# A change to a kernel

A Trainium2 kernel in raw Bass for eight cores. Each change is traced through the code before it is run; then its result is given, and at the end why.

## The inputs

From the reference program:

~~~python
D_MODEL = 1024
BATCH = 1
SEQ = 2048
DEPTH = 1
GRID_W = 64
CTX_LEN = 256
N_HEADS = 8
HEAD_DIM = 64
D_ATTN = N_HEADS * HEAD_DIM
D_HYENA = 512
HYENA_ORDER = 2
FILTER_HIDDEN = 64
POS_BANDS = 16
POS_FEATS = 1 + 2 * POS_BANDS
DECAY_TARGET = 1e-2
DECAY_FAST_PCT = 0.3
DECAY_SLOW_PCT = 1.5
D_FF = 2816
CONV_WIDTH = 3
WIN_ROWS = 8
WIN_COLS = 16
ROPE_BASE = 10000.0
RMS_EPS = 1e-6
N_BRANCHES = 2
N_MOD = 6
D_IN = 3 * D_ATTN + (HYENA_ORDER + 1) * D_HYENA + N_BRANCHES * D_MODEL
kernel_name = 'hybrid_na_hyena_convffn_dit_block'
~~~

The reference program's inputs, by name, type and shape, before any split over the cores:

~~~text
x: float32 [1, 2048, 1024]
c: float32 [1, 1024]
ctx: float32 [1, 256, 1024]
c_ctx: float32 [1024]
w_mod: float32 [1, 1024, 6144]
b_mod: float32 [1, 6144]
norm_mix_pre: float32 [1, 1024]
norm_mix_post: float32 [1, 1024]
norm_ffn_pre: float32 [1, 1024]
norm_ffn_post: float32 [1, 1024]
w_in: float32 [1, 1024, 5120]
b_in: float32 [1, 5120]
na_rpb: float32 [1, 8, 15, 31]
hy_conv_w: float32 [1, 3, 1536]
hy_conv_b: float32 [1, 1536]
hy_filt_w1: float32 [1, 33, 64]
hy_filt_b1: float32 [1, 64]
hy_filt_w2: float32 [1, 64, 64]
hy_filt_b2: float32 [1, 64]
hy_filt_w3: float32 [1, 64, 1024]
hy_filt_b3: float32 [1, 1024]
hy_sin_freq: float32 [1, 2, 64]
hy_decay: float32 [1, 2, 512]
hy_skip: float32 [1, 512]
w_o_na: float32 [1, 512, 1024]
w_o_hy: float32 [1, 512, 1024]
w_out: float32 [1, 1024, 1024]
ffn_w_up: float32 [1, 1024, 5632]
ffn_conv_w: float32 [1, 3, 5632]
ffn_conv_b: float32 [1, 5632]
ffn_w_down: float32 [1, 2816, 1024]
~~~

## The kernel

This version passes the check below. Parts that the changes do not touch are left out, as marked.

~~~python
from contextlib import ExitStack
import concourse.bass as bass
import numpy as np
from concourse import mybir
F32 = mybir.dt.float32
F32R = mybir.dt.float32r
ALU = mybir.AluOpType
ACT = mybir.ActivationFunctionType
AX = mybir.AxisListType
ds = bass.ds
P = 128
BANK = 512
CORES = 8
D_MODEL, SEQ, CTX = 1024, 2048, 256
KD = D_MODEL // P
N_HEADS, HEAD_DIM, GRID_W = 8, 64, 64
ROWS = SEQ // GRID_W
D_ATTN, D_HYENA, D_FF = 512, 512, 2816
KH = D_HYENA // P
# ... lines 20 to 26 left out
REACH = OWN + 4
SLOTS, OWN_SLOT = 13, 5
WIN = SLOTS * GRID_W
HALF_WIN = WIN // 2
# ... lines 31 to 34 left out
CXT = CTX // P
WT = (WIN - GRID_W) // P
KEY_TILES = CXT + WT + 1
Q0, K0, V0, U0, X00, GATE0, IN_CHUNKS = 0, 4, 8, 12, 20, 24, 40
# ... lines 39 to 42 left out
BLOCKS = SEQ // BLK
HALVES = BLOCKS + 1
# ... lines 45 to 63 left out
def scope(nc, ctx, tag):
    sems = []
    def sb(name, shape, dt=F32):
        return ctx.enter_context(nc.sbuf_tensor(f"{tag}_{name}", shape, dt))
    def ps(name, shape):
        return ctx.enter_context(nc.psum_tensor(f"{tag}_{name}", shape, F32))
    def sem(name):
        s = ctx.enter_context(nc.semaphore(f"{tag}_{name}"))
        sems.append(s)
        return s
    sb.tag = tag
# ... lines 75 to 88 left out
def setup_phase(nc, core):
    d = core.d
    with ExitStack() as ctx:
        sb, ps, sem, sems = scope(nc, ctx, "setup")
# ... lines 93 to 101 left out
def filter_phase(nc, core):
    d, vec, col = core.d, core.vec, core.norm_col
    half, quarter = SEQ, SEQ // 2
# ... lines 105 to 112 left out
    GROUPS, PER = MOD1 * P // BANK, BANK // P
    WM, XL, KABS, LAG, SQ = 4, 3, 4, 3, 4
    with ExitStack() as ctx:
        sb, ps, sem, sems = scope(nc, ctx, "filt")
        z, w1, w2 = sb("z", [2 * FEATS, half]), sb("w1", [2 * FEATS, P]), sb("w2", [P, P])
        w3 = sb("w3", [P, 2 * D_HYENA])
        sines = sb("sines", [P, 2, half])
        hid = sb("hid", [P, 4])
        decay = sb("decay", [P, 2, D_HYENA])
# ... lines 122 to 124 left out
        h1, h2, turns = (core.u[:, 1 + n, 0:half] for n in range(3))
# ... lines 126 to 128 left out
        dec = sb("dec", [P, 4, D_HYENA])
        kc = sb("kc", [P, 2, 2, D_HYENA])
        kabs = sb("kabs", [P, KABS, D_HYENA])
        ksel = sb("ksel", [P, 2, D_HYENA])
        knext = sb("knext", [1, D_HYENA])
        ksum = sb("ksum", [P, D_HYENA])
        sq, xsum = sb("sq", [P, SQ, BANK]), sb("xsum", [P, BANK])
        xl = sb("xl", [P, XL, WIN + CTX])
        rs, diag = sb("rs", [P, PER]), core.diag_first
        ps_h = ps("ps_h", [P, half])
# ... lines 139 to 141 left out
        x_in = [sem(f"x_in{h}") for h in range(2)]
# ... lines 143 to 162 left out
        block_ctx = ExitStack()
        block = block_ctx.enter_context(nc.Block())
        @block.sync
        def _(sp):
# ... lines 167 to 177 left out
            def load_local(k):
                if k >= XL:
                    sp.wait_ge(xl_used, k - XL + 1)
                sp.dma_start(xl[:, k % XL, 0:WIN], d["xw"][k]).then_inc(xl_in[k % XL], 16)
                sp.dma_start(xl[:, k % XL, WIN:], d["ctx"][k]).then_inc(xl_in[k % XL], 16)
            def load_tokens(g):
                for h in range(2):
                    half_k = slice(KD // 2 * h, KD // 2 * h + KD // 2)
                    sp.dma_start(core.x_group[:, g, half_k, :], d["x"][half_k, :, ds(BANK * g, BANK)].rearrange("k p t -> p k t")).then_inc(x_in[h], 16)
# ... lines 187 to 201 left out
            for h in range(2):
                sp.wait_ge(x_in[h], 16)
# ... lines 204 to 207 left out
            for c in range(FIRST):
                sp.dma_start(core.first_weights(c), d["w_in"][U0 + c]).then_inc(next_x, 16)
            for h in range(2):
                sp.wait_ge(x_in[h], 32)
# ... lines 212 to 229 left out
        def _(pe):
# ... lines 231 to 248 left out
            def tile(n):
# ... lines 250 to 258 left out
                nc.tensor.matmul(ps_h[:, ds(BANK * (n % 4), BANK)], sines[:, s, ds(P * t, P)], w3[:, ds(D_HYENA * s, D_HYENA)],
# ... lines 260 to 268 left out
            def local_squares(k):
                pe.wait_ge(xl_sq, k + 1)
                for row, lo, n in ((0, 0, HALF_WIN), (32, HALF_WIN, HALF_WIN), (64, WIN, CTX)):
# ... lines 272 to 299 left out
        def _(act):
            def square(k):
                if k % (KD // 2) == 0:
                    act.wait_ge(x_in[k // (KD // 2)], 16)
# ... lines 304 to 341 left out
            def magnitudes(n):
# ... lines 343 to 345 left out
                nc.scalar.activation(kabs[:, n % KABS, :], kc[:, n // 2 % 2, n % 2, :], ACT.Abs).then_inc(kabs_done, 1)
            def store(t):
                if t < 2:
                    for s in range(2):
                        act.wait_ge(kc_done, 2 * t + s + 1)
                        act.dma_start(d["kc"][BLOCKS * (1 - s), t], kc[:, t % 2, s, :]).then_inc(kc_stored[t % 2], 16)
                    return
                act.wait_ge(sel_done, t - 1)
                act.dma_start(d["kc"][t // 2, t % 2], ksel[:, t % 2, :]).then_inc(kc_stored[t % 2], 16)
# ... lines 355 to 379 left out
        def _(dve):
# ... lines 381 to 415 left out
            for t in range(N_T):
                r, b = t // 2, t % 2
                for s in range(2):
# ... lines 419 to 438 left out
                    nc.vector.tensor_tensor(kc[:, b, s, :], ps_h[:, ds(BANK * (n % 4), BANK)], dec[:, n % 4, :], ALU.mult).then_inc(kc_done, 1)
# ... lines 440 to 443 left out
                nc.vector.tensor_scalar(ksel[:, b, :], kc[:, b, 0, :], sel0(r), None, ALU.mult).then_inc(part, 1)
                if t == 2:
                    nc.vector.tensor_scalar(knext[:, :], kc[0:1, b, 0, :], sel1(r)[0:1, :], None, ALU.mult).then_inc(part, 1)
                dve.wait_ge(part, t if t > 2 else 2)
                if t == 2:
                    nc.vector.scalar_tensor_tensor(knext[:, :], kc[0:1, b, 1, :], sel0(r)[0:1, :], knext[:, :], ALU.mult, ALU.add)
                nc.vector.scalar_tensor_tensor(ksel[:, b, :], kc[:, b, 1, :], sel1(r), ksel[:, b, :], ALU.mult, ALU.add).then_inc(sel_done, 1)
            dve.wait_ge(xl_used, KD)
            nc.vector.tensor_scalar(core.rs[0:64, 0:HALF_WIN], ps_n[0:64, 0:HALF_WIN], RMS_EPS, None, ALU.add)
            nc.vector.tensor_scalar(core.rs[64:96, 0:CTX], ps_n[64:96, 0:CTX], RMS_EPS, None, ALU.add).then_inc(eps_added, 1)
# ... lines 454 to 465 left out
def hyena_input_phase(nc, core):
    d, vec, u, x_group = core.d, core.vec, core.u, core.x_group
    CHUNKS = 2 * KH
    GROUPS, PER = SEQ // BANK, BANK // P
    SLOTS_X, BANKS, OUTER = 14, 6, 2
    SQ_AT, MEAN_AT, SPREAD_AT = (0, 1, 2, 3), 4, 5
    with ExitStack() as ctx:
        sb, ps, sem, sems = scope(nc, ctx, "hyin")
        act_hi, act_lo = sb("act_hi", [P, SLOTS_X, BANK], F32R), sb("act_lo", [P, SLOTS_X, BANK], F32R)
        ring = Ring(nc, sb, sem, CHUNKS, FIRST)
# ... lines 476 to 481 left out
        x_in = [[sem(f"x_in{g}_{k}") for k in range(KD)] for g in range(2, GROUPS)]
# ... lines 483 to 485 left out
        mm_done, centre, carried, conv_step, conv_done, u_done, padded, own_step, own_rs_done = (
            sem(n) for n in ("mm_done", "centre", "carried", "conv_step", "conv_done", "u_done", "padded", "own_step", "own_rs_done"))
        block_ctx = ExitStack()
# ... lines 489 to 505 left out
        def _(sp):
            for g in range(2, GROUPS):
                for k in range(KD):
                    sp.wait_ge(act_lo_done, KD * (g - 2) + k + 1)
                    sp.dma_start(x_group[:, g % 2, k, :], d["x"][k][:, ds(BANK * g, BANK)]).then_inc(x_in[g - 2][k], 16)
        @block.gpsimd
        def _(pool):
            pool.memset(all_ones[:, :], 1.0).then_inc(ones_set, 1)
            for c in range(FIRST):
                ring.split_lo(pool, c, core.first_weights(c))
# ... lines 516 to 567 left out
        def _(act):
# ... lines 569 to 573 left out
            def square(g, k):
                if g >= 2:
                    act.wait_ge(x_in[g - 2][k], 16)
# ... lines 577 to 586 left out
            ring.split_hi(act, 0, core.first_weights(0))
            for k in range(KD):
                high(0, k)
                if k + 1 < FIRST:
                    ring.split_hi(act, k + 1, core.first_weights(k + 1))
# ... lines 592 to 613 left out
        def _(dve):
# ... lines 615 to 628 left out
            made, last_of = [0], {}
            def own_tokens(q, g):
                own = core.u_own[:, q, :]
                for j in range(2 * g - 1 if g else 0, 2 * g + 1):
                    part, mine = u[:, q, ds(BLK * j, LOCAL)], core.corec[:, OWN_BLK + j:OWN_BLK + j + 1]
                    if j == 0:
                        nc.vector.tensor_scalar(own, part, mine, None, ALU.mult).then_inc(own_step, 1)
                    else:
                        dve.wait_ge(own_step, last_of[q])
                        nc.vector.scalar_tensor_tensor(own, part, mine, own, ALU.mult, ALU.add).then_inc(own_step, 1)
                    made[0] += 1
                    last_of[q] = made[0]
# ... lines 641 to 696 left out
                    dve.wait_ge(spread, g + 2)
                    for k in range(KD):
                        scale(g + 1, k)
                    for k in range(KD):
                        low(g + 1, k)
            nc.vector.reciprocal(core.rs[:, :], core.rs[:, :]).then_inc(own_rs_done, 1)
            dve.wait_ge(own_rs_done, 1)
        block_ctx.close()
        clear(nc, sems)
def hyena_phase(nc, core):
    d, vec, u = core.d, core.vec, core.u
    W2 = 2 * D_HYENA
    PAIRS = 2
    NQ = REACH
    WQ, QB = 2, 2
    columns = [("x0", n) for n in range(KH)] + [("gate", n) for n in range(2 * KD)]
    with ExitStack() as ctx:
        sb, ps, sem, sems = scope(nc, ctx, "hy")
# ... lines 715 to 724 stand in the diff
        prod = sb("prod", [P, 2, 4, W2])
        total = sb("total", [P, FT, D_HYENA])
        corr = sb("corr", [BLOCKS, D_HYENA])
        u_own = core.u_own
        x_own, w_own = sb("x_own", [P, KD, NQ]), sb("w_own", [P, WQ, KD, P])
        pick, col = sb("pick", [P, 2, P]), sb("col", [P, 3, KD])
        own = ps("own", [P, QB, BANK])
        flip = ps("flip", [P, 2, D_HYENA])
        sums = ps("sums", [P, PAIRS, 2, BANK])
        dft_in, const_in, ends_in = sem("dft_in"), sem("const_in"), sem("ends_in")
        kc_in = [sem(f"kc_in{b}") for b in range(3)]
        flipped, ut_done, spec_mm, even_out, spec_done, k_step, prods, pool_prods, summed = (
            sem(n) for n in ("flipped", "ut_done", "spec_mm", "even_out", "spec_done", "k_step", "prods", "pool_prods", "summed"))
        last_summed = sem("last_summed")
        firsts, firsts_out, corr_step, inv_mm, scaled, y_done = (
            sem(n) for n in ("firsts", "firsts_out", "corr_step", "inv_mm", "scaled", "y_done"))
        own_step = sem("own_step")
# ... lines 742 to 747 stand in the diff
        work = [("half", 0)] + [w for i in range(1, HALVES) for w in (("half", i), ("block", BLOCKS - i))]
        made = {w: n + 1 for n, w in enumerate(work)}
        def columns_after(n):
            return range(n - 1, len(columns)) if n == len(work) - 1 else range(0)
        def columns_between(n):
            return range(max(n - 2 - (n == 3), 0), n - 1) if n > 2 else range(0)
        def by_pool(i):
            return i // 2
        def by_vector(i):
            return 4 * i - by_pool(i)
        @block.sync
        def _(sp):
            def load_columns(j):
                kind, m = columns[j]
                if j >= WQ:
                    sp.wait_ge(own_mm, j - WQ + 1)
                sp.dma_start(w_own[:, j % WQ, :, :], d["w_in"][(X00 if kind == "x0" else GATE0) + m]).then_inc(w_own_in[j % WQ], 16)
            sp.dma_start(dft[:, :, :, :], d["dft"]).then_inc(dft_in, 16)
            for i in range(2):
                sp.dma_start(kc[:, i, :, :], d["kc"][i].rearrange("s p c -> p s c")).then_inc(kc_in[i], 16)
            sp.dma_start(x_own[:, :, :], d["xw"][:, :, ds(REACH_AT, NQ)].rearrange("k p t -> p k t")).then_inc(own_in, 16)
            sp.dma_start(kc[:, 2, :, :], d["kc"][2].rearrange("s p c -> p s c")).then_inc(kc_in[2], 16)
            for j in range(WQ):
                load_columns(j)
            sp.dma_start(idft[:, :, :], d["idft"]).then_inc(const_in, 16)
            sp.dma_start(last_one[:, :], d["last_one"]).then_inc(const_in, 16)
            for j in range(BLOCKS):
                sp.dma_start(ends[j:j + 1, 0, :], d["kc"][BLOCKS - 1 - j, 0, 0:1, :]).then_inc(ends_in, 16)
                sp.dma_start(ends[j:j + 1, 1, :], d["kc"][BLOCKS + 1 - j, 0, 0:1, :] if j else d["kc_next"]).then_inc(ends_in, 16)
            for n, (kind, i) in enumerate(work):
                if kind == "half" and i + 3 < HALVES:
                    sp.wait_ge(spec_mm, 2 * (n + 1))
                    sp.dma_start(kc[:, i % 3, :, :], d["kc"][i + 3].rearrange("s p c -> p s c")).then_inc(kc_in[i % 3], 16)
# ... lines 781 to 786 stand in the diff
                for r in range(2):
                    m = 2 * n + r
                    if r:
                        for j in columns_between(n):
                            if j == QB - 1:
                                pe.wait_ge(own_scaled, KD)
                            project(j)
                    if m >= PAIRS:
                        before, odd = divmod(m - PAIRS, 2)
                        if odd:
                            pe.wait_ge(spec_done, 2 * before + 2)
                        else:
                            pe.wait_ge(even_out, before + 1)
                    for part in range(2):
                        last = nc.tensor.matmul(sums[:, m % PAIRS, part, :], dft[:, r, part, :], src[:, r, :], start=True, stop=True)
                    last.then_inc(spec_mm, 1)
            def project(j):
                pe.wait_ge(w_own_in[j % WQ], 16 * (j // WQ) + 16)
# ... lines 805 to 814 left out
            pe.wait_ge(pick_in, 16)
            near = HALF_WIN - REACH_AT
            nc.tensor.matmul(own[:, QB - 1, 0:near], pick[:, 0, :], core.rs[:, ds(REACH_AT, near)], start=True, stop=True)
            nc.tensor.matmul(own[:, QB - 1, near:NQ], pick[:, 1, :], core.rs[:, 0:NQ - near], start=True, stop=True).then_inc(spread, 1)
            pe.wait_ge(dft_in, 16)
            for n, (kind, i) in enumerate(work):
                if kind == "half":
                    if i:
                        for s in range(2):
# ... lines 824 to 830 left out
                            last.then_inc(flipped, 1)
                    pe.wait_ge(kc_in[i % 3], 16 * (i // 3) + 16)
                    spectrum(n, kc[:, i % 3, :, :])
# ... lines 834 to 843 left out
            for half, at in enumerate(halves):
                if half == 0:
# ... lines 846 to 848 left out
                for q in range(KH):
                    for f in at:
                        last = nc.tensor.matmul(out(q), total[:, f, ds(P * q, P)], idft[:, f, :], start=(f == 0), stop=(f == FT - 1))
                    if half:
# ... lines 853 to 858 left out
        def _(act):
            def own_columns(j):
                kind, m = columns[j]
                act.wait_ge(own_mm, j + 1)
                if kind == "x0":
# ... lines 864 to 868 left out
            act.dma_start(pick[:, :, :], d["pick"][:, 0:2, :]).then_inc(pick_in, 16)
            act.wait_ge(firsts, 1)
            nc.scalar.activation(corr[:, :], flip[0:BLOCKS, 0, :], ACT.Copy).then_inc(firsts_out, 1)
            for n, (kind, i) in enumerate(work):
                if kind == "half" and i:
                    for s in range(2):
                        act.wait_ge(flipped, 2 * (i - 1) + s + 1)
                        if i > 2:
                            act.wait_ge(spec_mm, 2 * made["block", BLOCKS - i + 2])
                        nc.scalar.activation(ut[:, i % 2, s, :], flip[:, s, :], ACT.Copy).then_inc(ut_done, 1)
                act.wait_ge(spec_mm, 2 * n + 1)
# ... lines 880 to 890 left out
        def _(dve):
# ... lines 892 to 894 left out
            def spectrum(n, dst):
                odd = sums[:, (2 * n + 1) % PAIRS, :, :]
                dve.wait_ge(even_out, n + 1)
                dve.wait_ge(spec_mm, 2 * n + 2)
# ... lines 899 to 904 left out
            for n, j in enumerate(range(BLOCKS - 3, BLOCKS)):
                for q in range(KH):
                    if n:
                        dve.wait_ge(own_step, KH * (n - 1) + q + 1)
                    nc.vector.scalar_tensor_tensor(u_own[:, q, :], u[:, q, ds(BLK * j, LOCAL)], core.corec[:, OWN_BLK + j:OWN_BLK + j + 1], u_own[:, q, :],
                                                   ALU.mult, ALU.add).then_inc(own_step, 1)
            spectrum(0, spec_d[:, 0, :, :])
            for i in range(1, HALVES):
# ... lines 913 to 915 left out
                spectrum(made["half", i] - 1, hi)
                dve.wait_ge(spec_done, 2 * made["half", i])
# ... lines 918 to 935 left out
                spectrum(made["block", BLOCKS - i] - 1, us)
                dve.wait_ge(k_step, 2 * i)
                dve.wait_ge(spec_done, 2 * made["block", BLOCKS - i])
# ... lines 939 to 949 left out
            dve.wait_ge(own_step, 3 * KH)
# ... lines 951 to 959 left out
        def _(pool):
# ... lines 961 to 963 left out
            for i in range(1, HALVES):
                us, ks, p = spec_u[:, i % 2, :, :], spec_k[:, i % 2, :, :], prod[:, i % 2, :, :]
                if i % 2 == 0:
                    pool.wait_ge(k_step, 2 * i)
                    pool.wait_ge(spec_done, 2 * made["block", BLOCKS - i])
# ... lines 969 to 990 left out
class Ring:
    def __init__(self, nc, sb, sem, slots, before=0):
        self.nc, self.slots, self.before = nc, slots, before
        shape = [P, slots, KD, P]
        self.hi = sb("w_hi", shape, F32R)
        with nc.sbuf_tensor(f"{sb.tag}_w_raw", shape, F32) as self.raw:
            pass
        self.lo = sb("w_lo", shape, F32R)
        self.come = [sem(f"w_in{b}") for b in range(slots)]
        self.hi_done, self.ready, self.used = sem("w_hi_done"), sem("w_ready"), sem("w_used")
    def load(self, sp, c, src, used=None):
        if c >= self.slots:
            sp.wait_ge(self.used, c - self.slots + 1 if used is None else used)
        sp.dma_start(self.raw[:, c % self.slots, :, :], src).then_inc(self.come[c % self.slots], 16)
    def split_hi(self, act, c, there=None):
        slot = c % self.slots
        if there is None:
            act.wait_ge(self.come[slot], 16 * ((c - self.before) // self.slots) + 16)
        self.nc.scalar.activation(self.hi[:, slot, :, :], self.raw[:, slot, :, :] if there is None else there, ACT.Copy).then_inc(self.hi_done, 1)
    def split_lo(self, pool, c, there=None):
        slot = c % self.slots
        pool.wait_ge(self.hi_done, c + 1)
        self.nc.gpsimd.tensor_tensor(self.lo[:, slot, :, :], self.raw[:, slot, :, :] if there is None else there,
                                     self.hi[:, slot, :, :].bitcast(F32), ALU.subtract).then_inc(self.ready, 1)
def local_phase(nc, core):
    d, vec, mod, corec = core.d, core.vec, core.mod, core.corec
    NQ = REACH
    BANKS = 6
    WM = 5
    MOD1, MOD2 = G_MIX, MOD_CHUNKS
    GROUPS = (MOD2 - MOD1) * P // BANK
# ... lines 1022 to 1033 stand in the diff
        q_rot = core.raw["q_rot"]
        q_bias = sb("q_bias", [P, KH])
        col = sb("col", [P, 2, 3, KD])
        acc = ps("acc", [P, BANKS, BANK])
        ms = ps("ms", [P, 2, BANK])
        cos, sin, partner = temp[:, 0, :], temp[:, 1, :], temp[:, 2:4, :]
        q_partner = partner.rearrange("p b t -> p (b t)")[:, 0:KH * NQ].rearrange("p (c t) -> p c t", t=NQ)
# ... lines 1041 to 1050 stand in the diff
        qp_in = sem("qp_in")
        cols, spread, rs_copied, scaled, act_hi_done, act_lo_done = (
            sem(n) for n in ("cols", "spread", "rs_copied", "scaled", "act_hi_done", "act_lo_done"))
        q_biased, evac, rot_step, rotated, x0_step, x0_done = (
            sem(n) for n in ("q_biased", "evac", "rot_step", "rotated", "x0_step", "x0_done"))
        order = [K0 + n for n in range(KH)] + [Q0 + n for n in range(KH)] + [V0 + n for n in range(KH)]
        jobs = ([("k", n) for n in range(KH)] + [("q", n) for n in range(KH)] + [("v", n) for n in range(2 * KEY_TILES)])
        banks, before, user, at_bank = [], [], {}, 0
        for kind, _n in jobs:
            mine = [(at_bank + m) % BANKS for m in range(3 if kind == "k" else 1)]
            at_bank += len(mine)
            banks.append(mine)
            before.append(max((user[b] for b in mine if b in user), default=None))
            user.update({b: len(banks) - 1 for b in mine})
        last_job = {}
        for j, (kind, n) in enumerate(jobs):
            c = {"k": n, "q": KH + n, "v": 2 * KH + 2 * (n // KEY_TILES) + 1}[kind]
            last_job[c] = j
            if kind == "v":
                last_job[c - 1] = j
        PIECES = KD * GROUPS
        FIRST_SUM = 2 * KH
        sums_at = {FIRST_SUM + (len(jobs) - FIRST_SUM) * (g + 1) // GROUPS - 1: g for g in range(GROUPS)}
        block_ctx = ExitStack()
        block = block_ctx.enter_context(nc.Block())
        def key_tile(t):
            if t < CXT:
                return ctx_hi, ctx_lo, ds(P * t, P), P
            if t < CXT + WT:
                return win_hi, win_lo, ds(GRID_W + P * (t - CXT), P), P
# ... lines 1081 to 1094 stand in the diff
            for c in range(2, ring.slots):
                load(c)
            for n in range(PIECES):
                g, kk = divmod(n, KD)
                if n >= WM:
                    sp.wait_ge(mod_step, n - WM + 1)
                sp.dma_start(wm[:, n % WM, :], d["w_mod"][:, kk // (KD // 2), kk % (KD // 2), ds(P * MOD1 + BANK * g, BANK)]).then_inc(wm_in[n % WM], 16)
        @block.gpsimd
        def _(pool):
            pool.memset(ones[:, :], 1.0).then_inc(ones_set, 1)
            for c in range(len(order)):
# ... lines 1106 to 1112 stand in the diff
            nc.tensor.matmul(acc[:, banks[0][2], CTX:2 * CTX], pick[:, 2, :], core.rs[:, 0:CTX], start=True, stop=True).then_inc(spread, 1)
            def window_keys(j, c, kk):
                w = ring.hi[:, c % ring.slots, kk, :], ring.lo[:, c % ring.slots, kk, :]
                for h in range(2):
                    at = ds(HALF_WIN * h, HALF_WIN)
                    product(nc, acc[:, banks[j][h], 0:HALF_WIN], *w, win_hi[:, kk, at], win_lo[:, kk, at], kk == 0, kk == KD - 1)
            def context_keys(j, c, kk):
                w = ring.hi[:, c % ring.slots, kk, :], ring.lo[:, c % ring.slots, kk, :]
                return product(nc, acc[:, banks[j][2], 0:CTX], *w, ctx_hi[:, kk, :], ctx_lo[:, kk, :], kk == 0, kk == KD - 1)
            def keys(j, c):
                for kk in range(KD):
                    window_keys(j, c, kk)
                    last = context_keys(j, c, kk)
                return last
            def modulation(g):
                pe.wait_ge(mod_step, KD * (g + 1))
                for n in range(PER):
                    last = nc.tensor.matmul(ms[:, 0, PER * g + n:PER * g + n + 1], mod_sum[:, g % 2, ds(P * n, P)], ones[:, :], start=True, stop=True)
                last.then_inc(mod_mm, 1)
            def values(j, n):
                half, t = divmod(n, KEY_TILES)
                hi, lo, at, size = key_tile(t)
                slot = (2 * KH + 2 * half) % ring.slots
# ... lines 1136 to 1146 left out
            for j, (kind, n) in enumerate(jobs):
                c = {"k": n, "q": KH + n, "v": 2 * KH + 2 * (n // KEY_TILES) + 1}[kind]
# ... lines 1149 to 1155 left out
                    pe.wait_ge(rs_copied, 1)
                    pe.wait_ge(act_lo_done, 2 * KD)
                    for m in range(2):
                        for kk in range(KD):
                            last = context_keys(m, m, kk)
                        last.then_inc(mm_done, 1)
                    continue
                if j == 1:
                    continue
                pe.wait_ge(ring.ready, c + 1)
                if before[j] is not None:
                    pe.wait_ge(evac, before[j] + 1)
                last = keys(j, c) if kind == "k" else values(j, n) if kind == "v" else columns(j, c)
                last.then_inc(mm_done, 1)
                if j in sums_at:
                    if sums_at[j] == 0:
                        pe.wait_ge(ones_set, 1)
                        pe.wait_ge(scaled, 2 * KD)
# ... lines 1174 to 1187 stand in the diff
            ring.split_hi(act, 2)
            ring.split_hi(act, 3)
            split = 4
            def bias(c):
                return vec[:, VEC["b_in"] + c:VEC["b_in"] + c + 1]
            def partners(dst, src, come):
                for blk in range(4):
                    row = 32 * (blk ^ 1)
                    act.dma_start(dst[32 * blk:32 * blk + 32], src[row:row + 32]).then_inc(come, 16)
            for j, (kind, n) in enumerate(jobs):
                act.wait_ge(mm_done, j + 1)
                src = acc[:, banks[j][0], :]
                if kind == "k":
                    if j == 0:
                        act.wait_ge(act_lo_done, 2 * KD)
                    lo, hi = min(banks[j][:2]), max(banks[j][:2])
                    nc.scalar.activation(k[:, n, :].rearrange("p (h t) -> p h t", h=2), acc[:, lo:hi + 1, 0:HALF_WIN], ACT.Identity, bias=bias(K0 + n))
                    nc.scalar.activation(kx[:, n, :], acc[:, banks[j][2], 0:CTX], ACT.Identity, bias=bias(K0 + n)).then_inc(evac, 1)
                elif kind == "v":
                    half, t = divmod(n, KEY_TILES)
                    size = key_tile(t)[3]
                    nc.scalar.activation(v[0:size, t, ds(2 * P * half, 2 * P)], src[0:size, 0:2 * P], ACT.Copy).then_inc(evac, 1)
# ... lines 1210 to 1219 left out
                    act.wait_ge(rotated, KH)
                    partners(q_partner, q, qp_in)
                for c in range(ring.slots, len(order)):
                    if last_job[c - ring.slots] == j:
                        ring.load(act, c, d["w_in"][order[c]], j + 1)
                while split < len(order) and last_job[split - ring.slots] < j:
                    ring.split_hi(act, split)
                    split += 1
        @block.vector
        def _(dve):
            nc.vector.tensor_scalar(q_bias[:, :], vec[:, VEC["b_in"] + Q0:VEC["b_in"] + Q0 + KH], HEAD_DIM ** -0.5, None, ALU.mult).then_inc(q_biased, 1)
            for m in range(2):
                nc.vector.tensor_scalar(col[:, m, 2, :], mod[:, SC_MIX:SC_MIX + KD, m], 1.0, None, ALU.add).then_inc(cols, 1)
                nc.vector.tensor_copy(col[:, m, 1, :], mod[:, SH_MIX:SH_MIX + KD, m]).then_inc(cols, 1)
            dve.wait_ge(cols, 4)
            for m in range(2):
                nc.vector.tensor_tensor(col[:, m, 0, :], col[:, m, 2, :], vec[:, VEC["mix_pre"]:VEC["mix_pre"] + KD], ALU.mult).then_inc(cols, 1)
# ... lines 1237 to 1243 stand in the diff
                    dve.wait_ge(rs_copied, 1)
                    dve.wait_ge(c_in, 16)
                    nc.vector.scalar_tensor_tensor(x_ctx[:, n - KD, :], x_ctx[:, n - KD, :], col[:, 1, 0, n - KD:n - KD + 1], rs_ctx[:, :],
                                                   ALU.mult, ALU.mult).then_inc(scaled, 1)
            dve.wait_ge(cols, 6)
            dve.wait_ge(spread, 1)
            scale(0)
            for n in range(2 * KD):
                if n + 1 < 2 * KD:
                    scale(n + 1)
                dve.wait_ge(act_hi_done, n + 1)
                if n < KD:
                    nc.vector.scalar_tensor_tensor(win_lo[:, n, :], x_win[:, n, :], col[:, 0, 1, n:n + 1], win_hi[:, n, :].bitcast(F32),
                                                   ALU.add, ALU.subtract).then_inc(act_lo_done, 1)
                else:
                    nc.vector.scalar_tensor_tensor(ctx_lo[:, n - KD, :], x_ctx[:, n - KD, :], col[:, 1, 1, n - KD:n - KD + 1],
                                                   ctx_hi[:, n - KD, :].bitcast(F32), ALU.add, ALU.subtract).then_inc(act_lo_done, 1)
            dve.wait_ge(rot_in, 32)
# ... lines 1262 to 1312 left out
def attention_phase(nc, core):
    d, vec = core.d, core.vec
    UNITS = N_HEADS * TILES
    EXT = CTX + NB
    E_BUFS = 4
    HQ = 2 * N_HEADS
    EXT_H = CTX + WIN
    with ExitStack() as ctx:
        sb, ps, sem, sems = scope(nc, ctx, "att")
        k_raw, k_lo = (t[:, 0:KH * WIN].rearrange("p (c t) -> p c t", t=WIN) for t in (core.raw["kv"], core.low["kv"]))
        v_raw, v_lo = (t[:, KH * WIN:].rearrange("p (t c) -> p t c", c=D_ATTN) for t in (core.raw["kv"], core.low["kv"]))
        kx_lo, q_lo, qr_lo = core.low["kx"], core.low["q"], core.low["q_rot"]
        k_hi, kx_hi = sb("k_hi", [P, KH, WIN], F32R), sb("kx_hi", [P, KH, CTX], F32R)
# ... lines 1326 to 1333 left out
        bias_h, mask_h, e_h = sb("bias_h", [HQ, EXT_H]), sb("mask_h", [HQ, WIN]), sb("e_h", [HQ, EXT_H])
        pth_hi, pth_lo = sb("pth_hi", [P, KEY_TILES, HQ], F32R), sb("pth_lo", [P, KEY_TILES, HQ], F32R)
        own_head, pick_side, o_h = sb("own_head", [HQ, D_ATTN]), sb("pick_side", [HQ, 2]), sb("o_h", [HQ, D_ATTN])
        core.early = sb("early", [P, EARLY, KD, P])
# ... lines 1338 to 1349 left out
        block_ctx = ExitStack()
        block = block_ctx.enter_context(nc.Block())
        whole = slice(None)
        parts = [(core.raw["kx"], kx_hi, kx_lo, whole), (core.raw["q"], q_hi, q_lo, whole), (core.raw["q_rot"], qr_hi, qr_lo, whole)] + [
# ... lines 1354 to 1362 left out
        halo_chunks = [(P * t, P, t) for t in range(CXT)] + [(CTX, GRID_W, KEY_TILES - 1)] + [
            (CTX + GRID_W + P * t, P, CXT + t) for t in range(WT)]
        @block.sync
        def _(sp):
            for dst, src in ((bias_h[:, CTX:], "rpb_halo"), (mask_h[:, :], "mask_halo"), (mask[:, :, :], "mask"),
                             (own_head[:, :], "own_head"), (pick_side[:, :], "pick_side")):
                sp.dma_start(dst, d[src]).then_inc(const_in, 16)
            for u in range(UNITS):
                if u >= 2:
                    sp.wait_ge(logits, u - 1)
                sp.dma_start(bias[:, u % 2, CTX:], d["rpb"][u // TILES, u % TILES]).then_inc(bias_in[u % 2], 16)
# ... lines 1374 to 1377 left out
        def _(pool):
            pool.memset(bias[:, :, 0:CTX], 0.0)
            pool.memset(bias_h[:, 0:CTX], 0.0)
# ... lines 1381 to 1389 left out
            nc.gpsimd.tensor_tensor(bias_h[:, CTX:], bias_h[:, CTX:], mask_h[:, :], ALU.add).then_inc(halo_bias, 1)
            for u in range(UNITS):
                pool.wait_ge(bias_in[u % 2], 16 * (u // 2) + 16)
                nc.gpsimd.tensor_tensor(bias[:, u % 2, CTX:], bias[:, u % 2, CTX:], mask[:, u % TILES, :], ALU.add).then_inc(masked, 1)
        @block.tensor
        def _(pe):
            def score(u):
# ... lines 1397 to 1404 left out
                triple(out[:, 0:CTX], q_hi[at, c, mine], q_lo[at, c, mine], kx_hi[at, c, :], kx_lo[at, c, :])
                for lo, n in ((0, BANK - CTX), (BANK - CTX, NB - BANK + CTX)):
                    keys = ds(first + lo, n)
                    last = triple(out[:, CTX + lo:CTX + lo + n], qr_hi[at, c, mine], qr_lo[at, c, mine], k_hi[at, c, keys], k_lo[at, c, keys])
# ... lines 1409 to 1433 left out
            def halo_scores():
                pe.wait_ge(halo_q, 1)
                for c in range(KH):
                    ends, mine = (c == 0, c == KH - 1), ds(HQ * c, HQ)
                    pe.wait_ge(split_l, K_SPLIT + c + 1)
                    triple(s_ps[0:HQ, 0, 0:CTX], qh_hi[:, 0, mine], qh_lo[:, 0, mine], kx_hi[:, c, :], kx_lo[:, c, :], *ends)
# ... lines 1440 to 1492 left out
        def _(act):
            for raw, hi, _lo, c in parts:
                nc.scalar.activation(hi[:, c, :], raw[:, c, :], ACT.Copy).then_inc(split_h, 1)
# ... lines 1496 to 1538 left out
        def _(dve):
            def split_low(n):
                raw, hi, lo, c = parts[n]
                dve.wait_ge(split_h, n + 1)
                nc.vector.tensor_tensor(lo[:, c, :], raw[:, c, :], hi[:, c, :].bitcast(F32), ALU.subtract).then_inc(split_l, 1)
# ... lines 1544 to 1585 left out
            nc.vector.tensor_tensor_reduce(out=e_h[:, 0:CTX], in0=hs[:, 0, 0:CTX], in1=bias_h[:, 0:CTX], scale=1.0, scalar=MASKED, op0=ALU.add,
                                           op1=ALU.max, accum_out=st[:, 4:5])
            for g in range(2):
                at = ds(CTX + HALF_WIN * g, HALF_WIN)
# ... lines 1590 to 1620 left out
def merge_phase(nc, core):
# ... lines 1622 to 1624 left out
    with ExitStack() as ctx:
        sb, ps, sem, sems = scope(nc, ctx, "merge")
        ring = core.ring
# ... lines 1628 to 1637 left out
        x_in = sem("x_in")
# ... lines 1639 to 1646 left out
        block_ctx = ExitStack()
        block = block_ctx.enter_context(nc.Block())
        parts = (core.y_na, core.y_hy)
        def residual(engine, ops, chunks, scaled, x1_done):
            engine.wait_ge(x_in, 16)
# ... lines 1652 to 1660 left out
        def _(sp):
# ... lines 1662 to 1667 left out
            for c in range(2):
                ring.load(sp, c, d["w_merge"][KD + c])
            sp.dma_start(x1[:, :, :], d["xw"][:, :, ds(REACH_AT + 1, LOCAL)].rearrange("k p t -> p k t")).then_inc(x_in, 16)
            for c in range(2, S):
                ring.load(sp, c, d["w_merge"][KD + c])
            for c in range(EARLY + RAW, KD):
                load_first(c)
            for c in range(S, KD):
                ring.load(sp, c, d["w_merge"][KD + c])
            for c in range(S):
                ring.load(sp, KD + c, d["w_up"][c])
        @block.gpsimd
        def _(pool):
            pool.memset(eps[:, :], RMS_EPS).then_inc(eps_set, 1)
            pool.wait_ge(cols, 4)
            for c in range(KD + S - 2):
                ring.split_lo(pool, c)
# ... lines 1685 to 1718 left out
        def _(act):
            nc.scalar.activation(table_ahead[:, :], core.mean[:, 0:1], ACT.Sqrt)
            for n in range(KD):
                act.wait_ge(mixed_done, n + 1)
                nc.scalar.activation(mix_hi[:, n, :], mixed[:, n % 2, :], ACT.Copy).then_inc(mix_hi_done, 1)
                if n < S:
                    ring.split_hi(act, n)
# ... lines 1726 to 1729 left out
            for n in range(KD):
# ... lines 1731 to 1735 left out
                if 0 < n < KD - 1:
                    ring.split_hi(act, n + S - 1)
# ... lines 1738 to 1776 left out
def feed_forward_phase(nc, core):
# ... lines 1778 to 1781 left out
    with ExitStack() as ctx:
        sb, ps, sem, sems = scope(nc, ctx, "up")
        ring = core.ring
# ... lines 1785 to 1801 left out
        block_ctx = ExitStack()
# ... lines 1803 to 1814 left out
        def _(sp):
            for c in range(S, N):
                ring.load(sp, base + c, d["w_up"][c])
            for k in range(S):
                ring.load(sp, base + N + k, d["w_down"][k].rearrange("p (n c) -> p n c", c=P))
            for k in range(S, FF_CHUNKS):
                ring.load(sp, below + k, d["w_down"][k].rearrange("p (n c) -> p n c", c=P))
# ... lines 1822 to 1829 left out
        def _(pool):
            for c in range(base + S - 2, base + N + S - 2):
                ring.split_lo(pool, c)
            pool.memset(eps[:, :], RMS_EPS).then_inc(eps_set, 1)
            for k in range(S - 2, FF_CHUNKS):
                ring.split_lo(pool, below + k)
# ... lines 1836 to 1873 left out
        def _(act):
# ... lines 1875 to 1883 left out
            for c in range(S - 2, S):
                ring.split_hi(act, base + c)
            for c in range(N):
                act.wait_ge(mm_done, base + c + 1)
                if 0 < c < N - 1:
                    ring.split_hi(act, base + c + S - 1)
# ... lines 1890 to 1899 left out
            for k in range(S - 2, FF_CHUNKS):
                ring.split_hi(act, below + k)
# ... lines 1902 to 1953 left out
KEPT = (("kx", [P, KH, CTX]), ("q", [P, KH, REACH]), ("q_rot", [P, KH, REACH]))
def layer_program(nc, d):
    core = Core(nc, d)
    core.raw, core.low = {}, {}
    d["kc"] = nc.dram_tensor("scratch_kc", (HALVES, 2, P, D_HYENA), F32).ap()
    d["kc_next"] = nc.dram_tensor("scratch_kc_next", (1, D_HYENA), F32).ap()
    with ExitStack() as ctx:
        def sb(stack, name, shape, dt=F32):
            return stack.enter_context(nc.sbuf_tensor(name, shape, dt))
        core.out_stored = ctx.enter_context(nc.semaphore("out_stored"))
        core.vec, core.corec = sb(ctx, "vec", [P, N_VEC]), sb(ctx, "corec", [P, N_COREC])
        core.mod, core.rnorm = sb(ctx, "mod", [P, MOD_CHUNKS, 2]), sb(ctx, "rnorm", [P, KH])
        core.mean, core.ident = sb(ctx, "mean", [P, P]), sb(ctx, "ident", [P, P])
        core.cond, core.rs = sb(ctx, "cond", [P, KD, 2]), sb(ctx, "rs", [P, BANK])
        setup_phase(nc, core)
        with ExitStack() as s:
            def views(*tensors):
                with ExitStack() as t:
                    return [sb(t, *tensor) for tensor in tensors]
            core.raw["kv"], = views(("kv", [P, KH * WIN + KEY_TILES * D_ATTN]))
            core.low["kv"], = views(("kv_lo", [P, KH * WIN + KEY_TILES * D_ATTN], F32R))
            core.x1, core.ffn_hi, core.ffn_lo, core.rs_mix, core.col = views(
                ("x1", [P, KD, LOCAL]), ("ffn_hi", [P, KD, LOCAL], F32R), ("ffn_lo", [P, KD, LOCAL], F32R), ("rs_mix", [P, 2, LOCAL]), ("col", [P, 4, KD]))
            core.u = sb(s, "u", [P, KH, SEQ + 2])
            core.u_own = core.y_hy = sb(s, "u_own", [P, KH, LOCAL])
            with ExitStack() as t:
                core.diag_first, core.x_group = sb(t, "diag_first", [P, BANK]), sb(t, "x_group", [P, 2, KD, BANK])
                core.norm_col, core.const = sb(t, "norm_col", [P, 3, KD]), sb(t, "const", [P, 4, 2 * KH])
                filter_phase(nc, core)
                hyena_input_phase(nc, core)
# ... lines 1984 to 1989 stand in the diff
                core.raw["kx"] = sb(t, *KEPT[0])
                core.x_ctx, = views(("x_ctx", [P, KD, CTX]))
                for name, shape in KEPT[1:]:
                    core.raw[name] = sb(t, name, shape)
                local_phase(nc, core)
                attention_phase(nc, core)
            core.branch = sb(s, "branch", [P, KD, LOCAL])
            sb_ring, _ps, sem_ring, _sems = scope(nc, s, "ring")
            core.ring = Ring(nc, sb_ring, sem_ring, 5)
            merge_phase(nc, core)
            core.hid_hi, core.hid_lo = sb(s, "hid_hi", [P, FF_CHUNKS, OWN], F32R), sb(s, "hid_lo", [P, FF_CHUNKS, OWN], F32R)
            feed_forward_phase(nc, core)
def window_rows(c):
    first = c * OWN // GRID_W - OWN_SLOT
    rows = list(range(first, first + SLOTS))
    if c == 0:
        return [8, 9, 7, 6, 5, 0, 1, 2, 3, 4, 7, 8, 9]
    if c == CORES - 1:
# ... lines 2008 to 2012 left out
def neighbours(tokens, slots):
    qr, qc = np.asarray(tokens) // GRID_W, np.asarray(tokens) % GRID_W
    kr, kc = np.repeat(slots, GRID_W), np.tile(np.arange(GRID_W), len(slots))
    fresh = np.array([s not in list(slots[:n]) for n, s in enumerate(slots)])
    start = np.clip(qc - WIN_COLS // 2, 0, GRID_W - WIN_COLS)[:, None]
    in_cols = (kc[None] >= start) & (kc[None] < start + WIN_COLS)
    in_rows = np.array([[r in row_window(a) for r in kr] for a in qr]) & np.repeat(fresh, GRID_W)[None]
    dr = np.clip(kr[None] - qr[:, None] + WIN_ROWS - 1, 0, 2 * WIN_ROWS - 2)
    dc = np.clip(kc[None] - qc[:, None], 1 - WIN_COLS, WIN_COLS - 1) + WIN_COLS - 1
# ... lines 2022 to 2024 left out
def shared_constants():
    f = np.float32
    a = {"ident": np.eye(P, dtype=f), "mean": np.full((P, P), 1.0 / D_MODEL, f)}
    pick = np.zeros((P, SEQ // BANK, P), f)
    for g in range(SEQ // BANK):
        pick[32 * g, g] = 1.0
    a["pick"] = pick
# ... lines 2032 to 2043 left out
def core_constants(c):
# ... lines 2045 to 2068 left out
    cos, sin = np.zeros((P, WIN), f), np.zeros((P, WIN), f)
# ... lines 2070 to 2077 left out
    halo = np.zeros((2, WIN), f)
# ... lines 2079 to 2083 left out
def core_layout(c, x_t, na_rpb):
# ... lines 2085 to 2087 left out
    a = {"xw": np.ascontiguousarray(x_t[:, tok]).reshape(KD, P, WIN)}
# ... lines 2089 to 2097 left out
    a["rpb_halo"] = np.ascontiguousarray(np.stack(halo, 1)).reshape(2 * N_HEADS, WIN)
    return a
def laid_out(x, c, ctx, c_ctx, w_mod, b_mod, norm_mix_pre, norm_mix_post, norm_ffn_pre, norm_ffn_post,
             w_in, b_in, na_rpb, hy_conv_w, hy_conv_b, hy_filt_w1, hy_filt_b1, hy_filt_w2, hy_filt_b2,
             hy_filt_w3, hy_filt_b3, hy_sin_freq, hy_decay, hy_skip, w_o_na, w_o_hy, w_out,
             ffn_w_up, ffn_conv_w, ffn_conv_b, ffn_w_down):
    def tiles(w):
        k, n = w.shape[0] // P, w.shape[1] // P
# ... lines 2106 to 2108 left out
    def pairs(v):
        s = v.shape[:-1]
        return np.swapaxes(v.reshape(*s, 2, FF_CHUNKS, P), -3, -2).reshape(*s, 2 * D_FF)
    def head_order(v):
        n = 2 * D_ATTN
        qk = v[..., :n].reshape(*v.shape[:-1], n // HEAD_DIM, HEAD_DIM)[..., HEAD_ORDER]
        return np.concatenate([qk.reshape(*v.shape[:-1], n), v[..., n:]], -1)
    def hyena_order(v):
        x0, x1, vv = np.split(v, 3, -1)
        s = v.shape[:-1]
        both = np.stack([x1.reshape(*s, KH, P), vv.reshape(*s, KH, P)], -2)
        return np.concatenate([both.reshape(*s, 2 * D_HYENA), x0], -1)
# ... lines 2121 to 2125 left out
    a["ctx"] = np.ascontiguousarray(ctx[0].T).reshape(KD, P, CTX)
    a["cond"] = np.ascontiguousarray(np.stack([cols(c[0]), cols(c_ctx)], -1))
    a["w_mod"] = np.ascontiguousarray(w_mod[0].reshape(2, KD // 2, P, MOD_CHUNKS * P).transpose(2, 0, 1, 3))
    a["w_in"] = tiles(in_order(w_in[0]))
# ... lines 2130 to 2138 left out
    a["filt_b3"] = hy_filt_b3[0].reshape(2, D_HYENA)
    a["decay"] = hy_decay[0]
    return a, [core_layout(n, x_t, na_rpb[0]) for n in range(CORES)]
def build_program(nc, shapes):
    d = {n: nc.dram_tensor(f"in_{n}", shape, mybir.dt.from_np(dtype), kind="ExternalInput").ap() for n, (shape, dtype) in shapes.items()}
    d["out"] = nc.dram_tensor("out", (KD, P, OWN), F32, kind="ExternalOutput").ap()
    layer_program(nc, d)
def kernel(**inputs):
# ... lines 2147 to 2153 left out
    build_program(nc, {n: (a.shape, a.dtype) for n, a in cores[0].items()})
    result = run_bass_kernel_spmd(nc, [{f"in_{n}": a for n, a in arrays_c.items()} for arrays_c in cores], core_ids=list(range(CORES)))
    return np.ascontiguousarray(np.concatenate([result.results[c]["out"].reshape(D_MODEL, OWN) for c in range(CORES)], 1).T)[None]
~~~

## The check

Each version is built for the chip and then run in the instruction-level simulator with its race detector on. The run must end, and the outputs must be finite and agree with the reference within bounds. A version can fail by a data race, a semaphore race, a deadlock, NaN or inf, wrong values, a read of memory that it has not written, or a refusal by the build. The simulator fills memory that was never written with NaN and refuses most reads of bytes that still belong to an earlier tile.

## Change 1, to the kernel above

~~~diff
--- before.py
+++ after.py
@@ -715,10 +715,10 @@
         dft = sb("dft", [P, 2, 2, P])
         idft = sb("idft", [P, FT, LOCAL])
         last_one = sb("last_one", [BLOCKS, LOCAL])
-        kc = sb("kc", [P, 3, 2, D_HYENA])
         ends = sb("ends", [BLOCKS, 2, D_HYENA])
         ut = sb("ut", [P, 2, 2, D_HYENA])
         even = sb("even", [P, 2, 2, D_HYENA])
+        kc = sb("kc", [P, 3, 2, D_HYENA])
         spec_d = sb("spec_d", [P, 2, FT, D_HYENA])
         spec_u = sb("spec_u", [P, 2, FT, D_HYENA])
         spec_k = sb("spec_k", [P, 2, FT, D_HYENA])
@@ -742,6 +742,7 @@
         pick_in, own_in, cols, spread, own_scaled, own_done, own_mm, own_out = (
             sem(n) for n in ("pick_in", "own_in", "cols", "spread", "own_scaled", "own_done", "own_mm", "own_out"))
         w_own_in = [sem(f"w_own_in{b}") for b in range(WQ)]
+        next_in = sem("next_in")
         block_ctx = ExitStack()
         block = block_ctx.enter_context(nc.Block())
         flat = lambda t: t.rearrange("p f c -> p (f c)")
@@ -781,6 +782,16 @@
                 for j in (*columns_between(n), *columns_after(n)):
                     if j + WQ < len(columns):
                         load_columns(j + WQ)
+                if (kind, i) == ("half", HALVES - 1):
+                    sp.wait_ge(own_step, 3 * KH)
+                    sp.wait_ge(flipped, 2 * (HALVES - 1))
+                    sp.dma_start(core.pick, d["pick"][:, 0:3, :]).then_inc(next_in, 16)
+                    for k in range(KD):
+                        sp.dma_start(core.x_win[:, k, :], d["xw"][k]).then_inc(next_in, 16)
+                    sp.wait_ge(spec_mm, 2 * made["half", HALVES - 1])
+                    for c in range(2):
+                        sp.dma_start(core.kvq_first[:, c, :, :], d["w_in"][K0 + c]).then_inc(next_in, 16)
+            sp.wait_ge(next_in, 16 * (1 + KD + 2))
         @block.tensor
         def _(pe):
             def spectrum(n, src):
@@ -1022,12 +1033,12 @@
     PER = BANK // P
     with ExitStack() as ctx:
         sb, ps, sem, sems = scope(nc, ctx, "loc")
-        ring = Ring(nc, sb, sem, 4)
+        ring = Ring(nc, sb, sem, 4, before=2)
         mm_done = ring.used
         win_hi, win_lo = sb("win_hi", [P, KD, WIN], F32R), sb("win_lo", [P, KD, WIN], F32R)
         ctx_hi, ctx_lo = sb("ctx_hi", [P, KD, CTX], F32R), sb("ctx_lo", [P, KD, CTX], F32R)
         temp = sb("temp", [P, 4, WIN])
-        rs_ctx, pick = sb("rs_ctx", [P, CTX]), sb("pick", [P, 3, P])
+        rs_ctx, pick = sb("rs_ctx", [P, CTX]), core.pick
         wm_and_sum, ones = sb("wm_and_sum", [P, WM + 2, BANK]), sb("ones", [P, 1])
         wm, mod_sum = wm_and_sum[:, 0:WM, :], wm_and_sum[:, WM:, :]
         x0 = sb("x0", [P, KH, LOCAL])
@@ -1041,10 +1052,9 @@
         kv = core.raw["kv"]
         k, v = kv[:, 0:KH * WIN].rearrange("p (c t) -> p c t", t=WIN), kv[:, KH * WIN:].rearrange("p (t c) -> p t c", c=D_ATTN)
         kx, q = core.raw["kx"], core.raw["q"]
-        x_win = kv[:, 0:KD * WIN].rearrange("p (c t) -> p c t", t=WIN)
+        x_win = core.x_win
         x_ctx = core.x_ctx[:, :, :]
-        x_in = [sem(f"x_in{k}") for k in range(KD)]
-        c_in, rot_in, pick_in = sem("c_in"), sem("rot_in"), sem("pick_in")
+        c_in, rot_in = sem("c_in"), sem("rot_in")
         wm_in = [sem(f"wm_in{m}") for m in range(WM)]
         ones_set, mod_step, mod_mm, mod_done = (sem(n) for n in ("ones_set", "mod_step", "mod_mm", "mod_done"))
         part_in = [sem(f"part_in{b}") for b in range(2)]
@@ -1081,14 +1091,8 @@
             return win_hi, win_lo, ds(0, GRID_W), GRID_W
         @block.sync
         def _(sp):
-            sp.dma_start(pick[:, :, :], d["pick"][:, 0:3, :]).then_inc(pick_in, 16)
             def load(c):
                 ring.load(sp, c, d["w_in"][order[c]], last_job[c - ring.slots] + 1 if c >= ring.slots else 0)
-            load(0)
-            for n in range(KD):
-                sp.dma_start(x_win[:, n, :], d["xw"][n]).then_inc(x_in[n], 16)
-                if n == 0:
-                    load(1)
             sp.dma_start(x_ctx, d["ctx"].rearrange("k p t -> p k t")).then_inc(c_in, 16)
             sp.dma_start(cos, d["cos"]).then_inc(rot_in, 16)
             sp.dma_start(sin, d["sin"]).then_inc(rot_in, 16)
@@ -1106,7 +1110,6 @@
                 ring.split_lo(pool, c)
         @block.tensor
         def _(pe):
-            pe.wait_ge(pick_in, 16)
             for h in range(2):
                 last = nc.tensor.matmul(ms[:, h, 0:HALF_WIN], pick[:, h, :], core.rs[:, 0:HALF_WIN], start=True, stop=True)
             last.then_inc(spread, 1)
@@ -1174,14 +1177,14 @@
                     modulation(sums_at[j])
         @block.scalar
         def _(act):
-            ring.split_hi(act, 0)
+            ring.split_hi(act, 0, ring.raw[:, 0, :, :])
             act.wait_ge(cols, 6)
             for m, (x, hi) in enumerate(((x_win, win_hi), (x_ctx, ctx_hi))):
                 for n in range(KD):
                     act.wait_ge(scaled, KD * m + n + 1)
                     nc.scalar.activation(hi[:, n, :], x[:, n, :], ACT.Identity, bias=col[:, m, 1, n:n + 1]).then_inc(act_hi_done, 1)
                     if m == 0 and n == 0:
-                        ring.split_hi(act, 1)
+                        ring.split_hi(act, 1, ring.raw[:, 1, :, :])
                         act.wait_ge(spread, 2)
                         nc.scalar.activation(rs_ctx[:, :], acc[:, banks[0][2], CTX:2 * CTX], ACT.Copy).then_inc(rs_copied, 1)
             act.wait_ge(q_biased, 1)
@@ -1237,7 +1240,6 @@
             win_halves = lambda n: x_win[:, n, :].rearrange("p (h t) -> p h t", h=2)
             def scale(n):
                 if n < KD:
-                    dve.wait_ge(x_in[n], 16)
                     nc.vector.scalar_tensor_tensor(win_halves(n), win_halves(n), col[:, 0, 0, n:n + 1], ms[:, :, 0:HALF_WIN], ALU.mult, ALU.mult
                                                    ).then_inc(scaled, 1)
                 else:
@@ -1984,6 +1986,14 @@
             core.gates = sb(s, "gates", [P, 2 * KD, LOCAL])
             core.x0_proj = sb(s, "x0_proj", [P, KH, REACH])
             core.y_na = core.x0_proj[:, :, 0:LOCAL]
+            kv = core.raw["kv"]
+            core.x_win = kv[:, 0:KD * WIN].rearrange("p (c t) -> p c t", t=WIN)
+            core.pick = kv[:, KD * WIN:KD * WIN + 3 * P].rearrange("p (g c) -> p g c", c=P)
+            with ExitStack() as t:
+                for name, shape in KEPT:
+                    sb(t, f"ahead_{name}", shape)
+                sb(t, "ahead_w_hi", [P, 4, KD, P], F32R)
+                core.kvq_first = sb(t, "kvq_first", [P, 2, KD, P])
             hyena_phase(nc, core)
             core.low["kx"], core.low["q"], core.low["q_rot"] = views(*((f"{name}_lo", shape, F32R) for name, shape in KEPT))
             with ExitStack() as t:
~~~

### Trace

1. Hunks in order.
- Hyena buffers: `kc` moves from before `ends` to after `even`.
- Hyena semaphores: `next_in` is added.
- Hyena sync queue: after half `HALVES - 1` come DMAs into `core.pick`, `core.x_win[:, k]` (8) and `core.kvq_first[:, c]` (2), with a final wait on `next_in`.
- Local ring: `before=2`; `pick` becomes `core.pick`.
- Local: `x_win` becomes `core.x_win`; semaphores `x_in` and `pick_in` go.
- Local sync: loads of pick, of weight chunks 0 and 1 and of the windows go.
- Local tensor: the pick wait goes.
- Local scalar: `split_hi` for 0 and 1 gets `there = ring.raw[:, 0 or 1]`, which skips the wait on `come`.
- Local vector: the wait on `x_in[n]` goes.
- `layer_program`: `core.x_win` and `core.pick` are views of `kv`; `kvq_first` is allocated behind dummies and freed.

2. Where is the `kv` view? WIN = 13 * 64 = 832 and KEY_TILES = 2 + 6 + 1 = 9, so `kv` has 3328 + 4608 = 7936 floats. `views` frees it at once, and `u` (4 * 2050 = 8200 floats) is allocated at the same start. `x_win` is floats 0 to 6656 and `pick` 6656 to 7040, all inside `kv` and over `u`. The new DMAs therefore overwrite `u`.

3. Is `u` still being read then? The vector queue reads it in the `own_step` loop, three blocks by KH = 4, giving 12 increments; the sync queue has `sp.wait_ge(own_step, 3 * KH)`. The tensor reads feed `flipped`, two per half from 1; the wait is `2 * (HALVES - 1)`, which is every increment. Matmuls complete in program order by the Trainium skill's page on TensorE, so earlier tensor reads of `u`, such as those behind `firsts`, are done if they are issued earlier. The tail after `own_step` is left out, but the printed readers are closed by these two waits.

4. Can the new waits deadlock? `kc` and `ends` indexing fits BLK = 256, BLOCKS = 8, HALVES = 9. `work` has 17 entries; half 8 is n = 15. At n = 15 `columns_between` gives range(13, 14), so column 15 is requested before the waits. Column 14 was requested at n = 14. The tensor queue at n = 15 needs column 13 only, requested at n = 13. `kc_in[2]` must reach 16 * 2 + 16 = 48: loads for halves 2, 5 and 8, the last issued after half 5. So `flipped` reaches 16 and `spec_mm` reaches 2 * 16 = 32 without a later sync instruction. At n = 16, `project(14)` has its column, and columns 16 on are requested after the wait on 32. No cycle.

5. Does `next_in` count right? 1 pick, 8 windows and 2 weights make 11 DMAs, 176 in all, and the wait is `16 * (1 + KD + 2)` = 176. Several DMAs share the semaphore, but the only wait takes the full total, which the Trainium skill's DMA page requires for landed data. The wait stands before the block closes and `clear`.

6. Which hyena buffer lies under `kvq_first`? Its offset from the common base is kx 1024 + q 1040 + q_rot 1040 = 3104, plus ahead_w_hi 4096, so it takes floats 7200 to 9248. In the hyena phase: dft 512; idft FT * LOCAL, with LOCAL = 258 and FT apparently 4 from the four-tile products, 1032; last_one 258; ends 1024; ut 2048; even 2048. `kc` starts near 6922 and ends near 9994, alignment aside. The whole of `kvq_first` lies in `kc`. Its last reader is the spectrum of half 8, and `sp.wait_ge(spec_mm, 2 * made["half", HALVES - 1])` covers it. With the old order it would have lain elsewhere, which accounts for the move.

7. Does that address match the ring's raw buffer? The local phase allocates kx, then q and q_rot (`x_ctx` is a freed view), then `Ring`: `w_hi` 4096 floats, then `w_raw`. `w_raw` starts at 3104 + 4096 = 7200. Slots 0 and 1 are exactly the 2048 floats of `kvq_first`, with layout [2, KD, P]. The physical bytes agree.

8. Do the ring counts hold with `before=2`? c = 2, 3: (c - 2) // 4 = 0, wait 16, one load each. c = 4 in slot 0: 2 // 4 = 0, wait 16; its first load on `come[0]` is chunk 4. c = 6: 4 // 4 = 1, wait 32, loads 2 and 6. c = 8: 6 // 4 = 1, wait 32, loads 4 and 8. Last, c = 11 in slot 3: 9 // 4 = 2, wait 48, loads 3, 7 and 11. All match.

9. Do the removed waits leave a gap? `x_in[n]`, `pick_in` and the two `come` waits guarded data that now lands before the hyena block ends. `pick` now lies in the `v` part: 6656 - 3328 = 3328, which is tile 6 second half and tile 7 start. The scalar writes to `v` wait for `mm_done`, incremented by matmuls later in order than those reading `pick`. No overwrite comes early.

10. Who writes the bytes of each new read, and under which name? `x_win` and `pick` are written and read through the one tensor `kv`; that closes. Chunks 0 and 1 are different. The DMA is `sp.dma_start(core.kvq_first[:, c, :, :], d["w_in"][K0 + c])`, whose tensor is `kvq_first`. The read is `ring.split_hi(act, 0, ring.raw[:, 0, :, :])`, whose tensor is `loc_w_raw`. With `load(0)` and `load(1)` removed, nothing writes slots 0 and 1 of `w_raw` under its own name before that read. The next such write is chunk 4, after the job that last uses chunk 0.

11. Is such a read allowed? The check refuses most reads of bytes that still belong to an earlier tile. These bytes were last written as `kvq_first`, a tile freed before the ring was made. The printed passing code keeps to one name in this situation: early weights are passed as `core.first_weights(c)` to both `split_hi` and `split_lo`, and `w_raw` is reloaded under its own name after `w_lo` has overwritten it. Here even the `there` argument names `ring.raw`. The Pool queue's `split_lo(pool, c)` reads `self.raw` for c = 0 and 1 too, so it meets the same condition after `hi_done`. On hardware the values would be right, since step 7 shows equal addresses.

12. Space and legality: the hyena total is unchanged, local loses the 384 floats of pick, and the temporary stack ends at 9248 floats, below what hyena takes. The new DMAs are plain fp32 DRAM to SBUF from the sync queue, with rows contiguous per partition. `next_in` is one semaphore against nine removed in local.

13. Weighing: ordering, counts, addresses and progress all close. One fault stands and is on every schedule: the first scalar instruction of the local phase, `split_hi` of chunk 0, reads `loc_w_raw` over bytes last written as `kvq_first`. The forecast is a refusal of that read as another tile's data. The remaining doubt is whether ownership is kept by tensor or only by written bytes; in the latter case the version would pass.

Verdict before the run: it reads memory that it has not written, or goes out of bounds (chance of passing: 36 in 100).

### Result

The version read memory that it had not written, or went out of bounds.

~~~text
RuntimeError: Attempt to read data for sbuf tensor loc_w_raw (id: 93) accessed memory that's potentially conflicting with
  - kvq_first (line 1964, 
~~~

## Trying a fix

Steps 10 and 11 found it: the message's `loc_w_raw` (id 93) is the name read by `split_hi`, while `kvq_first` (allocated at line 1964) owns the bytes. `split_lo` has the same slip for chunks 0 and 1, so both splits need `core.kvq_first`. The message is cut after 1964.

~~~diff
--- before.py
+++ after.py
@@ -1108,5 +1108,5 @@
             pool.memset(ones[:, :], 1.0).then_inc(ones_set, 1)
             for c in range(len(order)):
-                ring.split_lo(pool, c)
+                ring.split_lo(pool, c, core.kvq_first[:, c, :, :] if c < 2 else None)
         @block.tensor
         def _(pe):
@@ -1178,5 +1178,5 @@
         @block.scalar
         def _(act):
-            ring.split_hi(act, 0, ring.raw[:, 0, :, :])
+            ring.split_hi(act, 0, core.kvq_first[:, 0, :, :])
             act.wait_ge(cols, 6)
             for m, (x, hi) in enumerate(((x_win, win_hi), (x_ctx, ctx_hi))):
@@ -1185,5 +1185,5 @@
                     nc.scalar.activation(hi[:, n, :], x[:, n, :], ACT.Identity, bias=col[:, m, 1, n:n + 1]).then_inc(act_hi_done, 1)
                     if m == 0 and n == 0:
-                        ring.split_hi(act, 1, ring.raw[:, 1, :, :])
+                        ring.split_hi(act, 1, core.kvq_first[:, 1, :, :])
                         act.wait_ge(spread, 2)
                         nc.scalar.activation(rs_ctx[:, :], acc[:, banks[0][2], CTX:2 * CTX], ACT.Copy).then_inc(rs_copied, 1)
~~~

Both engines now read chunks 0 and 1 under the name that the DMA wrote. No count or allocation changes. `w_lo` still overwrites the same bytes in place, from float 7200, after `hi_done`, and chunk 4 is the first load of slot 0 in `w_raw`. The remaining risk is a second fault that the early stop hid, such as an unprinted reader of `u` under the new `kv` writes. That risk looks modest. Chance of passing: 86 in 100.

The patched version passed the check.

The patch only quiets the check: it changes the names under which the same bytes are read. The patched version was not run on a chip. It adds no wait and gives up no prefetch: the same addresses are read in the same order. The three edits ran together, so the `split_lo` edit was not tested alone. The second fault that the forecast allowed for, an unprinted reader of `u`, did not show.

## Why change 1 failed

The deciding rule comes from the check's statement: the simulator refuses most reads through one tensor of bytes last written under another, even where both start at the same address. Before the change, `load(0)` and `load(1)` wrote the chunks through `self.raw`, the tensor that both splits read.

A chip has only addresses: `sp.wait_ge(next_in, 16 * (1 + KD + 2))` takes the full count, after which the Trainium skill's DMA page says that the data has landed, so the values would be right there (not run).

On a chip. Only the checker objects to this; by the code and the pages no harm to the result on a chip follows (not run).

The trace in hindsight. The forecast was right. Step 10 decided it by comparing the written name with the read name, and step 7 had shown the equal addresses. Recounted, these hold: 7200 and 2048 floats, 12 for `own_step`, 16 for `flipped`, 32 for `spec_mm`, 176 for `next_in`, and ring waits of 16, 32 and 48. Step 6 inferred FT and LOCAL with left-out lines, and step 3 could not see every reader of `u`. The result settles the doubt in step 13: ownership follows the tensor name. The patched version keeps the prefetches and passes, so the simulator found no race or deadlock in them; that says nothing of the chip.

To carry over. When a load is moved ahead of a phase into a tensor laid over a later buffer, check that every early reader, here both `split_hi` and `split_lo`, uses the tensor the DMA wrote and not merely the same address.
